# A change to a kernel

A Trainium2 kernel in raw Bass. Each change is traced through the code before it is run; then its result is given, and at the end why.

## The inputs

From the reference program:

~~~python
D_MODEL = 1024
BATCH = 1
SEQ = 128
DEPTH = 1
DEC_BATCH = 1
DEC_SEQ = 512
PAST_LEN = 128
GRID_W = 64
HEAD_DIM = 64
N_HEADS = D_MODEL // 128
N_KV_HEADS = N_HEADS // 4
KV_GROUP = N_HEADS // N_KV_HEADS
ATTN_CH = N_HEADS * HEAD_DIM
KV_CH = N_KV_HEADS * HEAD_DIM
CONV_CH = D_MODEL // 2
CONV_WIDTH = 31
POOL_WINDOWS = (2, 4, 8, 16)
POOL_GROUPS = 4
POOL_CH = D_MODEL // 2
POOL_GROUP_CH = POOL_CH // POOL_GROUPS
FOURIER_HEADS = 4
FOURIER_CH = D_MODEL // 2
FOURIER_HEAD_CH = FOURIER_CH // FOURIER_HEADS
MIX_WIDTH = ATTN_CH + CONV_CH + POOL_CH + FOURIER_CH
IN_COLS = ATTN_CH + 2 * KV_CH + 2 * CONV_CH + POOL_CH + FOURIER_CH
N_EXPERT_GROUPS = 4
EXPERTS_PER_GROUP = 4
N_EXPERTS = N_EXPERT_GROUPS * EXPERTS_PER_GROUP
TOP_K_IN_GROUP = 2
EXPERT_FF = D_MODEL // 4
ROPE_THETA = 10000.0
ROPE_PAIRS_PER_AXIS = HEAD_DIM // 4
Q_BLOCK = 128
EPS = 1e-6
N_MOD = 6
kernel_name = 'hybrid_flow_prefix_trunk_step'
~~~

The reference program's inputs, by name, type and shape:

~~~text
x_prompt: float32 [1, 128, 1024]
x_sample: float32 [1, 512, 1024]
cache_k: float32 [1, 1, 128, 2, 64]
cache_v: float32 [1, 1, 128, 2, 64]
c: float32 [1, 1024]
c_ctx: float32 [1024]
w_ada: float32 [1, 1024, 6144]
b_ada: float32 [1, 6144]
norm_mix: float32 [1, 1024]
norm_ffn: float32 [1, 1024]
w_in: float32 [1, 1024, 2816]
w_out: float32 [1, 2048, 1024]
q_norm: float32 [1, 64]
k_norm: float32 [1, 64]
conv_w: float32 [1, 31, 512]
conv_b: float32 [1, 512]
conv_ln_g: float32 [1, 512]
conv_ln_b: float32 [1, 512]
pool_w: float32 [1, 4, 128, 128]
pool_scale: float32 [1, 512]
router_group_w: float32 [1, 1024, 4]
router_group_b: float32 [1, 4]
router_expert_w: float32 [1, 1024, 16]
router_expert_b: float32 [1, 16]
moe_w_gate: float32 [1, 16, 1024, 256]
moe_w_up: float32 [1, 16, 1024, 256]
moe_w_down: float32 [1, 16, 256, 1024]
final_norm: float32 [1024]
~~~

## The kernel

This version passes the check below. Parts that the changes do not touch are left out, as marked.

~~~python
from contextlib import ExitStack
import numpy as np
import concourse.bass as bass
from concourse import mybir
P = 128
D = 1024
KB = D // P
N_LAT, N_CTX = 512, 128
TOK = N_LAT + N_CTX
TT = TOK // P
LT = N_LAT // P
HEADS, KV, HD = 8, 2, 64
GRP = HEADS // KV
QKV = (HEADS + 2 * KV) * HD
TAPS = 31
HALF = TAPS // 2
CU = HALF + N_LAT + HALF + N_CTX + HALF
CY = N_LAT + HALF + N_CTX
WINDOWS = (2, 4, 8, 16)
PPAD = 8
PU = PPAD + N_LAT + PPAD + N_CTX + PPAD
NE, EPG, NG, FF = 16, 4, 4, 256
CHUNK = 2048
NRAW = 4
EPS = 1e-6
N_ADA = 3 * KB
W_IN = [(0, KB, 768, 256, "u", 0), (0, KB, 1280, 256, "gate", 0), (0, 4, 0, 512, "q", 0), (4, 4, 0, 512, "q", 0), (0, KB, 512, 256, "kv", 0),
        (0, KB, 1024, 256, "u", 2), (0, KB, 1536, 256, "gate", 2), (0, KB, 1792, 256, "pool", 0), (0, KB, 2048, 256, "pool", 2),
        (0, 4, 2304, 512, "fu", 0), (4, 4, 2304, 512, "fu", 0)]
N_WIN = len(W_IN)
WIDE = ("u", "gate", "pool")
HN = N_LAT // 2 + 1
ROW_C, ROW_NMIX, ROW_NFFN, ROW_FIN, ROW_BADA, ROW_CB, ROW_LG, ROW_LB, ROW_PS = 0, 16, 24, 32, 40, 88, 92, 96, 100
N_ROWS = 104
C_ID, C_DCH, C_DPR, C_EDGE, N_CST = 0, 128, 384, 640, 768
R_U, R_TID, R_TRASH, R_E, R_IOTA, R_SUM, N_RT = 0, 128, 133, 136, 152, 168, 188
N_OV = 10
NTILE = NE + N_OV
Q1 = NE // 2
SETS = 3
def build(nc, x_prompt, x_sample, cache_k, cache_v, c, c_ctx, w_ada, b_ada, norm_mix, norm_ffn, w_in, w_out,
# ... lines 42 to 46 left out
    ALU, ACT, AX = mybir.AluOpType, mybir.ActivationFunctionType, mybir.AxisListType
    MUL, ADD, SUB = ALU.mult, ALU.add, ALU.subtract
    STREAM = [("ada", n) for n in range(6)] + [("w_in", 0), ("ada", 6), ("ada", 7), ("w_in", 1)]
# ... lines 50 to 54 left out
    WO_SLOT = [raw_of % NRAW for raw_of in (STREAM.index(("w_in", N_WIN - 2)), STREAM.index(("dft", 0)), STREAM.index(("w_in", N_WIN - 1)), STREAM.index(("ada", N_ADA - 1)))]
    ATT_SLOT, CX_SLOT = WO_SLOT[2], WO_SLOT[3]
    RAW = 16512
    HL = RAW + 32768
    XT = HL + 32768
    R1 = XT + 20480
    R2 = R1 + 40960
    L = R2 + 40960
    SM = L + 40960
    place = [SM]
    def at(name, shape, off, dt=f32):
        return nc.alloc_sbuf_tensor_at(name, [P] + shape, dt, offset=off)
    def small(name, shape, dt=f32):
        n = 4
        for s in shape:
            n *= s
        place[0] += (-place[0]) % 32
        t = at(name, shape, place[0], dt)
        place[0] += n
        return t
# ... lines 75 to 134 left out
    def rsmall(name, shape, dt=f32):
        n = 4
        for s in shape:
            n *= s
        t = at(name, shape, rp[0], dt)
        rp[0] += n + (-n) % 32
        assert rp[0] <= R2 + 40960
        return t
# ... lines 143 to 156 left out
    M_SLOT = [R1 + 8192 * n for n in range(5)] + [R2 + 8192 * n for n in range(4)]
# ... lines 158 to 172 left out
    Y_SLOT = [M_SLOT[n] for n in (0, 1, 2, 6, 7)]
# ... lines 174 to 189 left out
    PS = ctx.enter_context(nc.psum_tensor("ps", [P, 4096], f32))
    def pair(n, w=TOK):
        return PS[:, 1024 * n:1024 * n + w]
    def halves(n):
        return PS[:, 1024 * n:1024 * n + 1024].rearrange("p (h x) -> p h x", h=2)[:, :, 0:TOK // 2]
    def bank(n, a=0, b=512):
        return PS[:, 512 * n + a:512 * n + b]
    def sem(name):
        return ctx.enter_context(nc.semaphore(name))
    def sems(names):
        return [sem(n) for n in names.split()]
    tile_moved = [sem(f"tile_moved{t}") for t in range(TT)]
    raw_in = [sem(f"raw_in{s}") for s in range(NRAW)]
    cst_in, rows_in, tabs_in, poolw_in, cache_in, out_sent, zlist_in, tiles_in, g1_in, rt_in, arow_in = sems(
        "cst_in rows_in tabs_in poolw_in cache_in out_sent zlist_in tiles_in g1_in rt_in arow_in")
    dve_chain, pool_chain = sems("dve_chain pool_chain")
    ones_set, rowsT, vec_made, cond_made, sq_made, var_made, rs_raw, xs_made, xT_ps, xn_made = sems(
        "ones_set rowsT vec_made cond_made sq_made var_made rs_raw xs_made xT_ps xn_made")
    ada_used, ada_clear, a1_made, a1T_ps, gain_made, hf_made, hhi_made, hlo_made = sems(
        "ada_used ada_clear a1_made a1T_ps gain_made hf_made hhi_made hlo_made")
    hi_made, lo_made, win_used, cleared, unit_ps, unit_out, glu_made, conv_made = sems(
        "hi_made lo_made win_used cleared unit_ps unit_out glu_made conv_made")
    qk_sq, qk_var, qk_rsraw, qk_made, pooled_made, arow_step, rows_sent = sems(
        "qk_sq qk_var qk_rsraw qk_made pooled_made arow_step rows_sent")
    sums_ps, mean_read, csq_made, fpq_ps, fpq_made, lnv_made, ln_raw, ln_app, silu_z, cmix_hi, cmix_lo = sems(
        "sums_ps mean_read csq_made fpq_ps fpq_made lnv_made ln_raw ln_app silu_z cmix_hi cmix_lo")
    pm_ps, pm_hi, pm_lo, fm_ps, fm_hi, fm_lo = sems("pm_ps pm_hi pm_lo fm_ps fm_hi fm_lo")
    khi_made, klo_made, v1_made, kT_ps, kT_made = sems("khi_made klo_made v1_made kT_ps kT_made")
    kB_set, qs_hi, qs_lo, qb_ps, qb_made, s_ps, mx_made, tail_made, m_made, st_ps, p_made, pv_step, cx_made = sems(
        "kB_set qs_hi qs_lo qb_ps qb_made s_ps mx_made tail_made m_made st_ps p_made pv_step cx_made")
    rd_made, cn_made, am_hi, am_lo = sems("rd_made cn_made am_hi am_lo")
    wo_hi, wo_lo, wo_used, mo_ps, x2_made = sems(
        "wo_hi wo_lo wo_used mo_ps x2_made")
    h2_gain, h2_made, x2T_ps, x2T_made, lg_ps, wrc_step = sems("h2_gain h2_made x2T_ps x2T_made lg_ps wrc_step")
    gsub_made, gexp_made, A_made, rank_ps, slots_made, hot_made, idx_ps, idx_made, np_made, iota_in = sems(
        "gsub_made gexp_made A_made rank_ps slots_made hot_made idx_ps idx_made np_made iota_in")
    m_in = [sem(f"m_in{n}") for n in range(3 * SETS)]
    hid_made = [sem(f"hid_made{s}") for s in range(SETS)]
    xg_in = [sem(f"xg_in{q}") for q in range(2)]
    y_sent = [sem(f"y_sent{q}") for q in range(2)]
    g_hi, u_hi, gu_split, dh_made, dl_made, xt_ps, xt_hi, xt_lo, gu_ps, sg_made, ht_ps, ht_hi, ht_lo, dn_ps, ys_made, idxc_made = sems(
        "g_hi u_hi gu_split dh_made dl_made xt_ps xt_hi xt_lo gu_ps sg_made ht_ps ht_hi ht_lo dn_ps ys_made idxc_made")
    ya_in = [sem(f"ya_in{t}") for t in range(TT)]
    ya_scaled, x3_made, yo_made = sems("ya_scaled x3_made yo_made")
    wa = w_ada[0].rearrange("(k p) n -> p k n", p=P)
    wi = w_in[0].rearrange("(k p) n -> p k n", p=P)
    wo = w_out[0].rearrange("(k p) n -> p k n", p=P)
    w_g = moe_w_gate[0].rearrange("e (p k) n -> p e k n", p=P)
    w_u = moe_w_up[0].rearrange("e (p k) n -> p e k n", p=P)
    w_d = moe_w_down[0].rearrange("e (f p) n -> p e f n", p=P)
    y_slots = y_rows.rearrange("(p s) n -> p s n", s=NTILE)
    vector_rows = ((ROW_C, c.rearrange("a (r p) -> (a r) p", p=P)),
                   (ROW_C + 8, c_ctx.rearrange("(r p) -> r p", p=P)),
                   (ROW_NMIX, norm_mix.rearrange("a (r p) -> (a r) p", p=P)),
                   (ROW_NFFN, norm_ffn.rearrange("a (r p) -> (a r) p", p=P)),
                   (ROW_FIN, final_norm.rearrange("(r p) -> r p", p=P)),
                   (ROW_BADA, b_ada.rearrange("a (r p) -> (a r) p", p=P)),
                   (ROW_CB, conv_b.rearrange("a (r p) -> (a r) p", p=P)),
                   (ROW_LG, conv_ln_g.rearrange("a (r p) -> (a r) p", p=P)),
                   (ROW_LB, conv_ln_b.rearrange("a (r p) -> (a r) p", p=P)),
                   (ROW_PS, pool_scale.rearrange("a (r p) -> (a r) p", p=P)))
    N_WO = 8
    WO_PART = (2, 3, 0, 1)
    FM_PAIR = (0, 2, 1, 0)
    PM_PAIR = (2, 1, 0, 3)
    def raw_count(n):
        return n % NRAW, 16 * (n // NRAW + 1)
    def wo_count(i):
        s = WO_SLOT[i % NRAW]
        return s, 16 * (len(range(s, len(STREAM), NRAW)) + i // NRAW + 1)
    def wait_raw(eng, what, i):
        s, v = raw_count(STREAM.index((what, i))) if what != "w_out" else wo_count(i)
        eng.wait_ge(raw_in[s], v)
        return raw[s]
    UNITS_OF = [0 if k0 + nk < KB else 2 if what in WIDE else TT for k0, nk, _, _, what, _ in W_IN]
    FIRST_UNIT = [sum(UNITS_OF[:j]) for j in range(N_WIN)]
    N_UNITS = sum(UNITS_OF)
    UNIT_BANK = [0, 2, 4, 0] + [2, 3, 4, 5, 0] + [1, 2, 3, 4, 5] + [0, 2, 4, 0, 2, 4, 0, 2] + [4, 5, 0, 1, 2]
    UNIT_BANKS = [{b, b + 1} if n < 4 or 14 <= n < 22 else {b} for n, b in enumerate(UNIT_BANK)]
    UNIT_WAIT = [max([v + 1 for v in range(u) if UNIT_BANKS[u] & UNIT_BANKS[v]], default=0) for u in range(N_UNITS)]
    def unit_of(what, blk):
        j = [n for n in range(N_WIN) if W_IN[n][4] == what and UNITS_OF[n] and blk - W_IN[n][5] in range(UNITS_OF[n])][0]
        return FIRST_UNIT[j] + blk - W_IN[j][5]
    def wait_lo(eng, j):
        eng.wait_ge(lo_made, j + 1)
    def mixrow(k):
        return mix1[:, k] if k < 4 else mix2[:, k] if k < 8 else mix2[:, k - 8] if k < 12 else mix1[:, k - 8]
    def raw_set(i):
        return i % SETS if isinstance(i, int) else NE % SETS
    def hi_set(i):
        return i % 2 if isinstance(i, int) else 0
    def xt_set(i):
        return i % 2 if isinstance(i, int) else 0
    def set_count(i):
        return i // SETS + 1 if isinstance(i, int) else i - (NE - NE // SETS - 1)
    def load_weights(eng, e, q, m):
        at_e = slice(e, e + 1) if isinstance(e, int) else bass.ds(e, 1)
        src = (w_g, w_u, w_d)[m][:, at_e, :, :].rearrange("p a k n -> p (a k) n")
        eng.dma_start(m_raw[3 * q + m][:, :].rearrange("p (k n) -> p k n", k=KB if m < 2 else 2), src).then_inc(m_in[3 * q + m], 16)
    UNITS = HEADS + KV
    def n_keys(u):
        return 5 if u < HEADS else 1
    def key_count(u, kt):
        return 5 * min(u, HEADS) + max(u - HEADS, 0) + kt
    def slot_count(u, t):
        return LT * min(u, HEADS) + max(u - HEADS, 0) + t
    QB = [("q", 0), ("q", 1), ("q", 2), ("m", 0)]
    for u in range(UNITS):
        QB += [("m", u + 1)] * (u + 1 < UNITS) + [("q", u + 3)] * (u + 3 < UNITS)
    def unit_q(u):
        if u < HEADS:
            return [qs[u % 3][:, t, :, :] for t in range(LT)]
        g = u - HEADS
        return [qc[:, GRP * g + h, :, :] for h in (0, 2, 1, 3)]
    block = ctx.enter_context(nc.Block())
    @block.sync
    def _(sp):
        def chunk(n, src, k):
            s = n % NRAW
            sp.dma_start(raw[s][:, :].rearrange("p (k n) -> p k n", k=k), src).then_inc(raw_in[s], 16)
        def slot_free(n):
            if n < NRAW:
                return
            what, i = STREAM[n - NRAW]
            if what == "ada":
                sp.wait_ge(ada_used, i + 1)
            elif what == "w_in":
                wait_lo(sp, i)
            else:
                sp.wait_ge(fpq_ps, 4)
        def w_out_chunk(i):
            n, cc, s = i // 4, WO_PART[i % 4], WO_SLOT[i % 4]
            if i >= NRAW:
                sp.wait_ge(wo_lo, i - NRAW + 1)
            sp.dma_start(raw[s][:, :].rearrange("p (k n) -> p k n", k=4), wo[:, 4 * cc:4 * cc + 4, n * 512:(n + 1) * 512]).then_inc(raw_in[s], 16)
        for row, src in vector_rows[0:6]:
            sp.dma_start(rows1[row:row + src.shape[0], :], src).then_inc(rows_in, 16)
        sp.wait_ge(rows_in, 16 * 11)
        for t in range(TT):
            sp.dma_start(x[:, t, :], x_sample[0, t * P:(t + 1) * P, :] if t < LT else x_prompt[0]).then_inc(tile_moved[t], 16)
        for n, (what, i) in enumerate(STREAM):
            slot_free(n)
            if what == "ada":
                chunk(n, wa[:, i % KB:i % KB + 1, i // KB * CHUNK:(i // KB + 1) * CHUNK], 1)
            elif what == "w_in":
                k, nk, col, cols = W_IN[i][0:4]
                chunk(n, wi[:, k:k + nk, col:col + cols], nk)
            else:
                chunk(n, dft_d.rearrange("(t p) n -> p t n", p=P), LT)
        sp.wait_ge(qk_made, 1)
        sp.dma_start(new_k[0, 0].rearrange("s h d -> s (h d)"), qkv[:, LT, 512:640]).then_inc(out_sent, 16)
        sp.dma_start(new_v[0, 0].rearrange("s h d -> s (h d)"), qkv[:, LT, 640:768]).then_inc(out_sent, 16)
        wait_lo(sp, N_WIN - 2)
        for cnd in range(2):
            sp.dma_start(frow[cnd:64:32, :], norm_ffn[0].rearrange("(j n) -> j n", j=2)).then_inc(arow_in, 16)
        sp.wait_ge(cleared, 3)
        for g in range(2):
            for cnd in range(2):
                sp.dma_start(brow[cnd:P:32, g, :], b_ada[0, 2 * D + g * CHUNK:2 * D + (g + 1) * CHUNK].rearrange("(j n) -> j n", j=4)).then_inc(arow_in, 16)
        sp.wait_ge(win_used, 2)
        sp.dma_start(ck[:, :], cache_k[0, 0].rearrange("s h d -> s (h d)")).then_inc(cache_in, 16)
        sp.dma_start(cv[:, :], cache_v[0, 0].rearrange("s h d -> s (h d)")).then_inc(cache_in, 16)
        sp.wait_ge(arow_step, 1)
        for g in range(2):
            for cnd in range(2):
                sp.dma_start(mod_rows[cnd, g * CHUNK:(g + 1) * CHUNK].rearrange("(j n) -> j n", j=4), arow[cnd:P:32, g, :]).then_inc(rows_sent, 16)
        sp.wait_ge(unit_ps, N_UNITS)
        sp.dma_start(pool_wt[:, :, :], pool_w[0].rearrange("g c d -> c g d")).then_inc(poolw_in, 16)
        w_out_chunk(0)
        sp.wait_ge(fpq_ps, 4)
        w_out_chunk(1)
        sp.wait_ge(rows_sent, 64)
        sp.wait_ge(pv_step, key_count(UNITS, 0))
        w_out_chunk(2)
        row = mod_rows.rearrange("c (v n) -> c v n", v=4)
        for cnd in range(2):
            sp.dma_start(g1t[:, cnd, :], row[cnd, 0].partition_broadcast(P)).then_inc(g1_in, 16)
        sp.wait_ge(am_lo, 6)
        w_out_chunk(3)
        w_out_chunk(4)
        w_out_chunk(5)
        sp.wait_ge(cmix_lo, 4)
        for cnd in range(2):
            sp.dma_start(sh2t[:, cnd, :], row[cnd, 1].partition_broadcast(P)).then_inc(tiles_in, 16)
            sp.dma_start(gain2t[:, cnd, :], row[cnd, 2].partition_broadcast(P)).then_inc(tiles_in, 16)
        sp.dma_start(fint[:, :], final_norm.partition_broadcast(P)).then_inc(tiles_in, 16)
        sp.dma_start(wr[:, :, 0:4], router_group_w[0].rearrange("(k p) n -> p k n", p=P)).then_inc(rt_in, 16)
        sp.dma_start(wr[:, :, 4:20], router_expert_w[0].rearrange("(k p) n -> p k n", p=P)).then_inc(rt_in, 16)
        sp.dma_start(rt[:, :], rt_d[:, 0:N_RT]).then_inc(rt_in, 16)
        sp.dma_start(rbias[:, 0:4], router_group_b[0].partition_broadcast(P)).then_inc(rt_in, 16)
        sp.dma_start(rbias[:, 4:20], router_expert_b[0].partition_broadcast(P)).then_inc(rt_in, 16)
        w_out_chunk(6)
        w_out_chunk(7)
        sp.wait_ge(mo_ps, 2 * TT)
        sp.dma_start(iota[:, :], rt_d[:, N_RT:N_RT + P]).then_inc(iota_in, 16)
        def store_rows(t):
            sp.wait_ge(h2_made, t + 1)
            sp.dma_start(h2_rows[t * P:(t + 1) * P, :], h2k[t][:, :]).then_inc(tile_moved[t], 16)
        for i in range(SETS):
            for m in range(3):
                load_weights(sp, i, i, m)
            for t in ((0, 1), (2, 3, 4), ())[i]:
                store_rows(t)
        sp.wait_ge(np_made, 1)
        extra = sp.value_load(npi[0:1, 0:1], min_val=1, max_val=N_OV)
        first_e = sp.value_load(tile_e[0:1, NE:NE + 1], min_val=0, max_val=NE - 1)
        for i in range(NE + 2 - SETS):
            if i + SETS <= NE:
                sp.wait_ge(hid_made[raw_set(i)], set_count(i))
                load_weights(sp, i + SETS if i + SETS < NE else first_e, raw_set(i), 0)
                load_weights(sp, i + SETS if i + SETS < NE else first_e, raw_set(i), 1)
            if i >= 1:
                sp.wait_ge(dn_ps, i)
                load_weights(sp, i - 1 + SETS if i - 1 + SETS < NE else first_e, raw_set(i - 1), 2)
        for cnd in range(2):
            sp.dma_start(g2t[:, cnd, :], row[cnd, 3].partition_broadcast(P)).then_inc(g1_in, 16)
        with sp.Fori(0, extra) as r:
            e = sp.value_load(tile_e[0:1, bass.ds(r + (NE + 1), 1)], min_val=0, max_val=NE - 1)
            sp.wait_ge(hid_made[NE % SETS], r + (NE // SETS + 1))
            load_weights(sp, e, NE % SETS, 0)
            load_weights(sp, e, NE % SETS, 1)
            sp.wait_ge(dn_ps, r + (NE + 1))
            load_weights(sp, e, NE % SETS, 2)
        sp.wait_ge(y_sent[1], 16 * Q1)
        sp.wait_ge(y_sent[0], extra * 16 + 16 * Q1)
        for t in range(TT):
            sp.wait_ge(yo_made, t + 1)
            sp.dma_start(y_sample[0, t * P:(t + 1) * P, :] if t < LT else y_prompt[0], yb[t][:, :]).then_inc(tile_moved[t], 16)
        for t in range(TT):
            sp.wait_ge(tile_moved[t], 48)
        sp.wait_ge(rows_sent, 64)
        sp.wait_ge(zlist_in, 16)
        sp.wait_ge(out_sent, 32)
    @block.tensor
    def _(pe):
        pe.wait_ge(cst_in, 16)
        pe.wait_ge(rows_in, 16 * 11)
        idc = cst[:, C_ID:C_ID + P]
        pe.transpose(bank(5, 0, N_ROWS), rows1[0:N_ROWS, :], idc[0:N_ROWS, 0:N_ROWS])
        pe.transpose(bank(5, 128, 128 + 4 * TAPS), rows2[0:4 * TAPS, :], idc[0:4 * TAPS, 0:4 * TAPS]).then_inc(rowsT, 1)
        def transposes():
            for k in range(KB):
                if k == 0:
                    pe.wait_ge(xs_made, TT)
                if k >= 3:
                    pe.wait_ge(xn_made, k - 2)
                for t in range(TT):
                    tr = pe.transpose(pair(k % 3)[:, t * P:(t + 1) * P], xs[:, t, k * P:(k + 1) * P], idc)
                tr.then_inc(xT_ps, 1)
        def ada_chunk(n):
            k, w = n % KB, wait_raw(pe, "ada", n)
            if n == KB:
                pe.wait_ge(ada_clear, 2)
            if n == 2 * KB:
                pe.wait_ge(a1_made, 1)
            for j in range(4):
                mm = pe.matmul(bank(7 if n // KB == 1 else 6)[32 * j:32 * j + 2, :], condT[:, k, :], w[:, 512 * j:512 * (j + 1)], start=(k == 0), stop=(k == KB - 1))
            mm.then_inc(ada_used, 1)
        pe.wait_ge(cond_made, 1)
        pe.wait_ge(ada_clear, 1)
        for n in range(KB):
            ada_chunk(n)
            if n == 4:
                transposes()
        pe.wait_ge(a1_made, 1)
        pe.wait_ge(xn_made, KB)
        for b in range(4):
            tr = pe.transpose(bank(5, b * P, (b + 1) * P), a1q[:, b * P:(b + 1) * P], idc)
        tr.then_inc(a1T_ps, 1)
        def split_mm(out, wh, wl, mh, ml, first, last):
            pe.matmul(out, wh, mh, start=first, stop=False)
            pe.matmul(out, wh, ml, start=False, stop=False)
            return pe.matmul(out, wl, mh, start=False, stop=last)
        for j, (k0, nk, _, cols, what, _) in enumerate(W_IN):
            wait_lo(pe, j)
            hi = w_hi[j % 2][:, :].rearrange("p (k n) -> p k n", k=nk)
            lo = w_lo[j % 2][:, :].rearrange("p (k n) -> p k n", k=nk)
            ends = k0 + nk == KB
            for v in range(2 if what in WIDE else TT):
                u = FIRST_UNIT[j] + v
                if UNIT_WAIT[u] and k0 == 0:
                    pe.wait_ge(unit_out, UNIT_WAIT[u])
                for k in range(nk):
                    first, last = k0 + k == 0, k0 + k == KB - 1
                    if u == 0:
                        pe.wait_ge(hlo_made, k + 1)
                    if what in WIDE:
                        out = halves(UNIT_BANK[u] // 2)
                        wh, wl = hi[:, k, v * P:(v + 1) * P], lo[:, k, v * P:(v + 1) * P]
                        for c in range(2):
                            tok = slice(c * TOK // 2, (c + 1) * TOK // 2)
                            pe.matmul(out[:, c], wh, hT[:, k, 0, tok], start=first, stop=False)
                            pe.matmul(out[:, c], wh, hT[:, k, 1, tok], start=False, stop=False)
                        for c in range(2):
                            tok = slice(c * TOK // 2, (c + 1) * TOK // 2)
                            mm = pe.matmul(out[:, c], wl, hT[:, k, 0, tok], start=False, stop=last)
                    else:
                        tok = slice(v * P, (v + 1) * P)
                        out = bank(UNIT_BANK[u], 0, cols)
                        mm = split_mm(out, hT[:, k0 + k, 0, tok], hT[:, k0 + k, 1, tok], hi[:, k, :], lo[:, k, :], first, last)
                if ends:
                    mm.then_inc(unit_ps, 1)
            if not ends:
                mm.then_inc(win_used, 1)
            for n in range(KB + 2 * j, min(KB + 2 * j + 2, N_ADA)):
                ada_chunk(n)
        pe.wait_ge(unit_out, N_UNITS)
        def over_channels(out, row):
            for a, b in ((0, 512), (512, CY)):
                mm = pe.matmul(out[:, a:b], ones[:, :], row[:, a:b], start=True, stop=True)
            return mm
        table = wait_raw(pe, "dft", 0)[:, :].rearrange("p (t n) -> p t n", t=LT)
        def keys_T(kt):
            if kt == 0:
                pe.wait_ge(arow_step, 3)
            pe.wait_ge(klo_made, kt + 1)
            if kt >= 2:
                pe.wait_ge(kT_made, kt - 1)
            for n in range(4):
                hl, j = n // 2, n % 2
                tr = pe.transpose(bank(6 + kt % 2, n * P, (n + 1) * P), ks[kt % 2][:, hl, j, :, :].rearrange("p a d -> p (a d)").bitcast(f32), ident[:, :])
            tr.then_inc(kT_ps, 1)
        for h in range(4):
            if h == 3:
                pe.wait_ge(fpq_made, 1)
            out = pair((1 + h) % 3, D).rearrange("p (a n) -> p a n", a=2)
            for t in range(LT):
                chans = fu[:, t, h * P:(h + 1) * P]
                pe.matmul(out[:, 0, 0:HN], chans, table[:, t, 0:HN], start=(t == 0), stop=(t == LT - 1))
                pe.matmul(out[:, 1, 0:HN - 2], chans, table[:, t, HN:N_LAT], start=(t == 0), stop=(t == LT - 1))
            for part in range(2):
                mm = pe.matmul(out[:, part, HN:HN + P], fu[:, LT, h * P:(h + 1) * P], cst[:, C_DPR + part * P:C_DPR + (part + 1) * P], start=True, stop=True)
            mm.then_inc(fpq_ps, 1)
            if h == 0:
                pe.wait_ge(arow_step, 1)
                for g in range(2):
                    for b in range(4):
                        tr = pe.transpose(bank(6 + g, b * P, (b + 1) * P), arow[:, g, b * P:(b + 1) * P], ident[:, :])
                tr.then_inc(arow_step, 1)
            else:
                keys_T(2 * h - 2)
                keys_T(2 * h - 1)
        for h in range(4):
            pe.wait_ge(fpq_made, (3, 3, 4, 4)[h])
            if h == 3:
                pe.wait_ge(fm_lo, 1)
            out = pair(FM_PAIR[h])
            for a, b in ((0, N_LAT), (N_LAT, TOK)):
                pe.matmul(out[:, a:b], cst[:, C_DCH:C_DCH + P], fpq[:, h, 0, a:b], start=True, stop=False)
                mm = pe.matmul(out[:, a:b], cst[:, C_DCH + P:C_DCH + 2 * P], fpq[:, h, 1, a:b], start=False, stop=True)
            mm.then_inc(fm_ps, 1)
        pe.wait_ge(poolw_in, 16)
        pe.wait_ge(pooled_made, 1)
        for g in range(4):
            if g < 3:
                pe.wait_ge(fm_lo, g + 2)
            else:
                pe.wait_ge(kT_made, 6)
            out = pair(PM_PAIR[g])
            pe.matmul(out[:, 0:N_LAT], pool_wt[:, g, :], pool_u[:, g, PPAD:PPAD + N_LAT], start=True, stop=True)
            pe.matmul(out[:, N_LAT:TOK], pool_wt[:, g, :], pool_u[:, g, 2 * PPAD + N_LAT:2 * PPAD + TOK], start=True, stop=True).then_inc(pm_ps, 1)
        pe.wait_ge(pm_lo, 1)
        def to_rows(what, u):
            n = QB.index((what, u))
            if n:
                pe.wait_ge(qb_made, n)
            pe.wait_ge(qs_lo, (u if u < 3 else u + 1) + 1 if u < HEADS else 4) if what == "q" else pe.wait_ge(m_made, u + 1)
            for j, q in enumerate(unit_q(u)):
                tr = pe.transpose(bank(5, j * P, (j + 1) * P), q.rearrange("p a d -> p (a d)").bitcast(f32), ident[:, :])
            tr.then_inc(qb_ps, 1)
        def scores(u, t):
            n = slot_count(u, t)
            pe.wait_ge(qb_made, QB.index(("q", u)) + 1)
            if n >= 2:
                pe.wait_ge(mx_made, n - 1)
            if u < HEADS:
                g, q = u // GRP, qT[u % 4][:, t * P:(t + 1) * P]
                if u and t == 0:
                    pe.wait_ge(tail_made, u)
                pe.matmul(bank(2, t * P, (t + 1) * P), q, kH[:, g, 512:640], start=True, stop=True)
                mm = pe.matmul(bank(n % 2), q, kH[:, g, 0:512], start=True, stop=True)
            else:
                g = u - HEADS
                for j in range(GRP):
                    mm = pe.matmul(bank(n % 2, j * P, (j + 1) * P), qT[u % 4][:, j * P:(j + 1) * P], kH[:, g, 640:768], start=True, stop=True)
            mm.then_inc(s_ps, 1)
        def scores_T(u, kt):
            n = key_count(u, kt)
            g, key = (u // GRP, kt * P) if u < HEADS else (u - HEADS, 5 * P)
            if kt == 0:
                pe.wait_ge(qb_made, QB.index(("m", u)) + 1)
            if n >= 2:
                pe.wait_ge(p_made, n - 1)
            pe.matmul(bank(3 + n % 2), kH[:, g, key:key + P], qT[u % 4][:, :], start=True, stop=False)
            pe.matmul(bank(3 + n % 2), kB[:, g, key:key + P], qT2[u % 2][:, :], start=False, stop=True).then_inc(st_ps, 1)
        def values(u, kt):
            n = key_count(u, kt)
            pe.wait_ge(p_made, n + 1)
            if kt == 0 and u >= 2:
                pe.wait_ge(cx_made, u - 1)
            out = bank(6 + u % 2)
            if u < HEADS:
                o = u % 2
                mm = pe.matmul(out, v1[:, kt, u // GRP, o:o + 2, :].rearrange("p a d -> p (a d)"), pb[n % 6][:, :], start=(kt == 0), stop=(kt == 4))
            else:
                for o in range(2):
                    half = slice(o * 256, (o + 1) * 256)
                    mm = pe.matmul(out[:, half], v1[:, 5, u - HEADS, o:o + 2, :].rearrange("p a d -> p (a d)"), pb[n % 6][:, half], start=True, stop=True)
            mm.then_inc(pv_step, 1)
        for u in range(3):
# ... lines 600 to 623 left out
        def rows_T(t):
            pe.wait_ge(x2_made, TT + t + 1)
            if t == 2 or t == 3:
                pe.wait_ge(x2T_made, t - 1)
            out = pair((2, 3, 2, 3, 0)[t], D)
            for k in range(KB):
                tr = pe.transpose(out[:, k * P:(k + 1) * P], x[:, t, k * P:(k + 1) * P], ident[:, :])
            tr.then_inc(x2T_ps, 1)
        def logits(a, b):
            pe.wait_ge(x2T_made, b)
            for h in range(2):
                for j in range(4):
                    k = 4 * h + j
                    mm = pe.matmul(pair(1)[32 * j:32 * j + 32, a * P:b * P], wrc[:, k, a // LT, :], x2T[:, k, a * P:b * P], start=(h == 0), stop=(h == 1))
            mm.then_inc(lg_ps, 1)
        def logits_by_token(t):
            return pe.matmul(bank(4, 20 * t, 20 * t + 20), lgT[:, t * P:(t + 1) * P], rt[:, R_SUM:R_SUM + 20], start=True, stop=True)
        for i in range(N_WO):
            n, cc = i // 4, WO_PART[i % 4]
# ... lines 643 to 669 left out
            if i == 5:
                pe.wait_ge(wrc_step, 1)
                pe.matmul(bank(5, 0, 40), ones[:, :], shs[:, :, :].rearrange("p c n -> p (c n)"), start=True, stop=True).then_inc(wrc_step, 1)
        for t in range(2, TT):
            rows_T(t)
# ... lines 675 to 683 left out
        used = AA[:, :, :, :].rearrange("p t g e -> p (t g e)")
        pe.matmul(bank(1, 0, TT * NE), rt[:, R_U:R_U + P], used, start=True, stop=True)
        pe.matmul(bank(1, 128, 128 + TT * NE), ones[:, :], used, start=True, stop=True).then_inc(rank_ps, 1)
        pe.wait_ge(hot_made, 1)
        for n in range(2 * TT):
            a, t = n // TT, n % TT
            mm = pe.matmul(bank(0, 0, NTILE + 2), lane_hot[:, a, t, :], tile_row[:, a, t, :], start=(n == 0), stop=(n == 2 * TT - 1))
        mm.then_inc(idx_ps, 1)
        def tokens(i, q, count):
            pe.wait_ge(xg_in[q], count)
            if not isinstance(i, int) or i >= 2:
                pe.wait_ge(xt_lo, i)
            out = pair(3 if isinstance(i, int) and i == 1 else 0, D)
            if isinstance(i, int) and i == 0:
                pe.wait_ge(idx_made, 1)
            rows = xg[q][:, :].rearrange("p (c k) -> p k c", k=KB)
            for k in range(KB):
                tr = pe.transpose(out[:, k * P:(k + 1) * P], rows[:, k], ident[:, :])
            tr.then_inc(xt_ps, 1)
        def gate_up(i):
            q, s = hi_set(i), raw_set(i)
            pe.wait_ge(gu_split, i * 2 + 2)
            pe.wait_ge(xt_lo, i + 1)
            out = bank(2 + q)
            for k in range(KB):
                pe.matmul(out, xt_h[q][:, k, :], gu_hi[q][:, k, :], start=(k == 0), stop=False)
                for u in range(2):
                    pe.matmul(out[:, u * FF:(u + 1) * FF], xt_h[q][:, k, :], gu_lo[s][u][:, k, :], start=False, stop=False)
                mm = pe.matmul(out, xt_l[q][:, k, :], gu_hi[q][:, k, :], start=False, stop=(k == KB - 1))
            mm.then_inc(gu_ps, 1)
        def hidden_T(i):
            pe.wait_ge(hid_made[raw_set(i)], set_count(i))
            if not isinstance(i, int) or i >= 1:
                pe.wait_ge(ht_lo, i)
            for f in range(2):
                tr = pe.transpose(bank(4, f * P, (f + 1) * P), hid[:, f * P:(f + 1) * P], ident[:, :])
            tr.then_inc(ht_ps, 1)
        def down(i):
            q, s = hi_set(i), raw_set(i)
            pe.wait_ge(ht_lo, i + 1)
            pe.wait_ge(dl_made, i + 1)
            if not isinstance(i, int) or i >= 1:
                pe.wait_ge(ys_made, i)
            for f in range(2):
                for n in range(2):
                    half = slice(n * 512, (n + 1) * 512)
                    mm = split_mm(bank(6 + n), ht_h[q][:, f, :], ht_l[q][:, f, :], d_hi[q][:, f, half], d_lo[s][:, f, half], f == 0, f == 1)
            mm.then_inc(dn_ps, 1)
# ... lines 732 to 750 left out
    def _(act):
        act.dma_start(cst[:, C_ID:C_ID + P], cst_d[:, C_ID:C_ID + P]).then_inc(cst_in, 16)
        for row, src in vector_rows[6:10]:
            act.dma_start(rows1[row:row + src.shape[0], :], src).then_inc(rows_in, 16)
        act.dma_start(rows2[0:4 * TAPS, :], conv_w[0].rearrange("w (r p) -> (w r) p", p=P)).then_inc(rows_in, 16)
        act.dma_start(cst[:, P:N_CST], cst_d[:, P:N_CST]).then_inc(tabs_in, 16)
        act.wait_ge(vec_made, 1)
# ... lines 758 to 767 left out
        def split_hi(j):
            if j >= 2:
                if UNITS_OF[j - 2] == 0:
                    act.wait_ge(win_used, 1 if j - 2 < 8 else 2)
                else:
                    act.wait_ge(unit_ps, FIRST_UNIT[j - 2] + UNITS_OF[j - 2])
            act.activation(w_hi[j % 2][:, :], wait_raw(act, "w_in", j)[:, :], ACT.Copy).then_inc(hi_made, 1)
# ... lines 775 to 818 left out
        def keys_out(kt):
            act.wait_ge(kT_ps, kt + 1)
            act.activation(kH[:, :, kt * P:(kt + 1) * P], bank(6 + kt % 2, 0, 256).rearrange("p (j s) -> p j s", j=KV), ACT.Copy)
            act.activation(kB[0:HD, :, kt * P:(kt + 1) * P], bank(6 + kt % 2, 256, 512)[0:HD, :].rearrange("p (j s) -> p j s", j=KV), ACT.Copy).then_inc(kT_made, 1)
# ... lines 823 to 825 left out
        def key_high(kt):
            ksrc = ck[:, :] if kt == 0 else qkv[:, kt - 1, 512:640]
            if kt >= 2:
                act.wait_ge(kT_ps, kt - 1)
            act.activation(ks[kt % 2][:, 0, :, :, :], ksrc.rearrange("p (j d) -> p j d", j=KV).unsqueeze(2).broadcast_to([P, KV, 2, HD]),
                           ACT.Copy).then_inc(khi_made, 1)
        def spectrum(h):
            act.wait_ge(fpq_ps, h + 1)
            got = pair((1 + h) % 3, D).rearrange("p (a n) -> p a n", a=2)
            act.activation(fpq[:, h, 0, 0:HN], got[:, 0, 0:HN], ACT.Copy)
            act.activation(fpq[:, h, 1, 1:HN - 1], got[:, 1, 0:HN - 2], ACT.Copy)
            act.activation(fpq[:, h, 0, HN:N_LAT], got[:, 0, HN - 2:0:-1], ACT.Copy)
            act.activation(fpq[:, h, :, N_LAT:TOK], got[:, :, HN:HN + P], ACT.Copy)
            act.activation(fpq[:, h, 1, HN:N_LAT], got[:, 1, HN - 3::-1], ACT.Copy, scale=-1.0).then_inc(fpq_made, 1)
# ... lines 840 to 856 left out
        def queries_hi(u):
            if u >= 3:
                act.wait_ge(qb_ps, QB.index(("m", u - 3)) + 1)
            act.activation(qs[u % 3][:, :, 0, :], qkv[:, 0:LT, u * HD:(u + 1) * HD], ACT.Copy).then_inc(qs_hi, 1)
        def rows_out(what, u):
            act.wait_ge(qb_ps, QB.index((what, u)) + 1)
            act.activation((qT[u % 4] if what == "q" else qT2[u % 2])[:, :], bank(5), ACT.Copy).then_inc(qb_made, 1)
        def probs(u, kt):
            n = key_count(u, kt)
            act.wait_ge(st_ps, n + 1)
            if n >= 6:
                act.wait_ge(pv_step, n - 5)
            act.activation(pb[n % 6][:, :], bank(3 + n % 2), ACT.Exp, scale=HD ** -0.5).then_inc(p_made, 1)
# ... lines 870 to 884 left out
        def attn_hi(e):
            act.wait_ge(cn_made, e + 1)
            if e < 4:
                act.activation(mix1[:, e, 0, 0:N_LAT], cx[:, :], ACT.Copy).then_inc(am_hi, 1)
            else:
                g = e - 4
                act.activation(mix1[:, 2 * g:2 * g + 2, 0, N_LAT:TOK], cxp[g][:, :].rearrange("p (b q) -> p b q", b=2), ACT.Copy).then_inc(am_hi, 1)
# ... lines 892 to 952 left out
        def silu(blk):
            act.wait_ge(ln_app, blk + 1)
            for a, b, o in ((0, N_LAT, 0), (N_LAT, TOK, HALF)):
                act.activation(zc[blk][:, a:b], cy[:, blk, a + o:b + o], ACT.Silu, bias=vec[:, ROW_LB + blk:ROW_LB + blk + 1],
                               scale=vec[:, ROW_LG + blk:ROW_LG + blk + 1]).then_inc(silu_z, 1)
# ... lines 958 to 962 left out
        def square(n, t):
            act.wait_ge(x2_made, TT * n + t + 1)
            if n or t >= 2:
                act.wait_ge(sq_made, TT + TT * n + t - 1)
            act.activation(sq_out[(TT * n + t) % 2][:, :], x[:, t, n * 512:(n + 1) * 512], ACT.Square, accum_out=ss[:, TT * n + t:TT * n + t + 1]).then_inc(sq_made, 1)
        def root(a, b, count):
            act.wait_ge(var_made, count)
            act.activation(rs_x[:, a:b], var_x[:, a:b], ACT.Sqrt).then_inc(rs_raw, 1)
        def rows_out_T(t):
            act.wait_ge(x2T_ps, t + 1)
            act.activation(x2T[:, :, t * P:(t + 1) * P], pair((2, 3, 2, 3, 0)[t], D).rearrange("p (k n) -> p k n", k=KB), ACT.Copy).then_inc(x2T_made, 1)
        def logits_out(n, a, b):
            act.wait_ge(lg_ps, n)
            act.activation(lgT[:, a * P:b * P], pair(1)[:, a * P:b * P], ACT.Copy).then_inc(x2T_made, 1)
# ... lines 977 to 995 left out
        def gate_up_hi(i, u):
            q, s = hi_set(i), raw_set(i)
            act.wait_ge(m_in[3 * s + u], 16 * set_count(i))
            act.activation(gu_hi[q][:, :, u * FF:(u + 1) * FF], m_raw[3 * s + u][:, :].rearrange("p (k n) -> p k n", k=KB),
                           ACT.Copy).then_inc((g_hi, u_hi)[u], 1)
        def down_hi(i):
            q, s = hi_set(i), raw_set(i)
            act.wait_ge(m_in[3 * s + 2], 16 * set_count(i))
            act.activation(d_hi[q][:, :, :].rearrange("p f n -> p (f n)"), m_raw[3 * s + 2][:, :], ACT.Copy).then_inc(dh_made, 1)
# ... lines 1005 to 1017 left out
        def tokens_hi(i):
            act.wait_ge(xt_ps, i + 1)
            act.activation(xt_h[xt_set(i)][:, :, :].rearrange("p k n -> p (k n)"), pair(3 if isinstance(i, int) and i == 1 else 0, D), ACT.Copy).then_inc(xt_hi, 1)
        def silu_gate(i):
            act.wait_ge(gu_ps, i + 1)
            act.activation(sg[:, :], bank(2 + hi_set(i), 0, FF), ACT.Silu).then_inc(sg_made, 1)
        def hidden_hi(i):
            act.wait_ge(ht_ps, i + 1)
            act.activation(ht_h[hi_set(i)][:, :, :].rearrange("p f n -> p (f n)"), bank(4, 0, FF), ACT.Copy).then_inc(ht_hi, 1)
        def out_rows(i):
            q = i % 2 if isinstance(i, int) else 0
            act.wait_ge(dn_ps, i + 1)
            if not isinstance(i, int):
                act.wait_ge(y_sent[0], i * 16 - 16 * (NE - Q1))
            elif i >= 2:
                act.wait_ge(y_sent[q], 16 * (i // 2))
            act.activation(ys[q][:, :], pair(3, D), ACT.Copy).then_inc(ys_made, 1)
            act.wait_ge(ys_made, i + 1)
            at_i = slice(i, i + 1) if isinstance(i, int) else bass.ds(i, 1)
            act.dma_start(y_slots[:, at_i, :].rearrange("p a n -> p (a n)"), ys[q][:, :]).then_inc(y_sent[q], 16)
# ... lines 1038 to 1063 left out
        def scale_first(t):
            act.wait_ge(ya_in[t], 32)
            act.activation(ya[t][:, :], ya[t][:, :], ACT.Copy, scale=gates[:, 0, t:t + 1]).then_inc(ya_scaled, 1)
        def roots(n, b):
            act.wait_ge(var_made, 4 + n)
            act.activation(rs_x[:, 3 * n:b], var_x[:, 3 * n:b], ACT.Sqrt).then_inc(rs_raw, 1)
# ... lines 1070 to 1082 left out
    def _(pool):
        def link(ins, n=[0]):
            ins.then_inc(pool_chain, 1)
            n[0] += 1
            pool.wait_ge(pool_chain, n[0])
# ... lines 1088 to 1098 left out
        for g, w in enumerate(WINDOWS):
# ... lines 1100 to 1111 left out
            assert a <= PPAD and b >= PU - PPAD
            for q, (e, left) in enumerate(((PPAD, True), (PPAD + N_LAT, False), (2 * PPAD + N_LAT, True), (2 * PPAD + TOK, False))):
                n = w // 2
                e0 = e if left else e - n
# ... lines 1116 to 1136 left out
        def gather(i):
            pool.indirect_dma_start(xg[i % 2][:, :], None, h2_rows, bass.IndirectOffsetOnAxis(ap=idx[:, i:i + 1], axis=0)).then_inc(xg_in[i % 2], 16)
# ... lines 1139 to 1163 left out
    def _(dve):
        def link(ins, n=[0]):
            ins.then_inc(dve_chain, 1)
            n[0] += 1
            dve.wait_ge(dve_chain, n[0])
        def newton(y, v, tmp):
            link(dve.tensor_tensor(tmp, y, y, MUL))
            link(dve.tensor_tensor(tmp, tmp, v, MUL))
            link(dve.tensor_scalar(tmp, tmp, -0.5, 1.5, MUL, ADD))
            link(dve.tensor_tensor(y, y, tmp, MUL))
        def refine(y, v, tmp):
            link(dve.reciprocal(y, y))
            newton(y, v, tmp)
# ... lines 1177 to 1190 left out
        def split_lo(j):
            dve.wait_ge(hi_made, j + 1)
            dve.tensor_tensor(w_lo[j % 2][:, :], raw[raw_count(STREAM.index(("w_in", j)))[0]][:, :], w_hi[j % 2][:, :].bitcast(f32), SUB).then_inc(lo_made, 1)
# ... lines 1194 to 1201 left out
        def modulate(k):
            if k >= 2:
                dve.wait_ge(hlo_made, k - 1)
            for cnd, (a, b) in enumerate(((0, N_LAT), (N_LAT, TOK))):
                ins = dve.tensor_scalar(hf[k % 2][:, a:b], xn[:, k, a:b], gain1[:, k, cnd:cnd + 1], mods[:, k, cnd:cnd + 1], MUL, ADD)
            ins.then_inc(hf_made, 1)
# ... lines 1208 to 1213 left out
        def glu(blk):
            dve.wait_ge(unit_out, unit_of("gate", blk) + 1)
            link(dve.tensor_tensor(cu[:, blk, HALF:HALF + N_LAT], cu[:, blk, HALF:HALF + N_LAT], gate_s[blk % 2][:, 0:N_LAT], MUL))
            dve.tensor_tensor(cu[:, blk, 2 * HALF + N_LAT:2 * HALF + TOK], cu[:, blk, 2 * HALF + N_LAT:2 * HALF + TOK],
                              gate_s[blk % 2][:, N_LAT:TOK], MUL).then_inc(glu_made, 1)
        taps = [(blk, i) for blk in range(4) for i in range(TAPS)]
        def conv(count):
            for _ in range(count):
                blk, i = taps.pop(0)
                w = tapw[:, 4 * i + blk:4 * i + blk + 1]
# ... lines 1224 to 1237 left out
        def squares_sum():
            for t in range(TT):
                dve.wait_ge(qk_sq, t + 1)
                link(dve.tensor_reduce(ss_qk[:, 10 * t:10 * t + 10], qsq[t][:, :].rearrange("p (h d) -> p h d", d=HD), AX.X, ADD))
            dve.tensor_scalar(ss_qk[:, :], ss_qk[:, :], 1.0 / HD, EPS, MUL, ADD).then_inc(qk_var, 1)
# ... lines 1243 to 1325 left out
        def queries_lo(u):
            dve.wait_ge(qs_hi, u + 1 if u < 3 else u + 2)
            dve.tensor_tensor(qs[u % 3][:, :, 1, :], qkv[:, 0:LT, u * HD:(u + 1) * HD], qs[u % 3][:, :, 0, :].bitcast(f32), SUB).then_inc(qs_lo, 1)
# ... lines 1329 to 1343 left out
        def negated(u):
            m = ss_qk[:, 4 * u:4 * u + 4]
            if u < HEADS:
                m, hi, lo = m.unsqueeze(2), qs[u % 3][:, :, 1, 0:1], qs[u % 3][:, :, 1, 1:2]
            else:
                m = m.rearrange("p (o b) -> p o b", o=2).unsqueeze(3)
                rows = qc[:, GRP * (u - HEADS):GRP * (u - HEADS) + GRP, 1, 0:2].rearrange("p (b o) x -> p o b x", o=2)
                hi, lo = rows[:, :, :, 0:1], rows[:, :, :, 1:2]
            link(dve.tensor_scalar(hi, m, -1.0, None, MUL))
            dve.scalar_tensor_tensor(out=lo, in0=m, scalar=-1.0, in1=hi.bitcast(f32), op0=MUL, op1=SUB).then_inc(m_made, 1)
        def width(e):
            return N_LAT if e < 4 else 256
        def inverse(e, half):
            dve.wait_ge(cx_made, 2 * e + 2 if e < 4 else e + 5)
            cols = slice(half * width(e) // 2, (half + 1) * width(e) // 2)
            d = dn if e < 4 else dnp[e - 4]
            dve.reciprocal(d[:, cols], d[:, cols]).then_inc(rd_made, 1)
        def normal(e):
            dve.wait_ge(rd_made, 2 * e + 2)
            c, d = (cx, dn) if e < 4 else (cxp[e - 4], dnp[e - 4])
            dve.tensor_tensor(c[:, :], c[:, :], d[:, :], MUL).then_inc(cn_made, 1)
        def attn_lo(e):
            dve.wait_ge(am_hi, e + 1)
            if e < 4:
                hi, lo, src = mix1[:, e, 0, 0:N_LAT], mix1[:, e, 1, 0:N_LAT], cx[:, :]
            else:
                g = e - 4
                hi, lo = (mix1[:, 2 * g:2 * g + 2, hl, N_LAT:TOK] for hl in range(2))
                src = cxp[g][:, :].rearrange("p (b q) -> p b q", b=2)
            dve.tensor_tensor(lo, src, hi.bitcast(f32), SUB).then_inc(am_lo, 1)
# ... lines 1374 to 1446 left out
        def mixed(n, t):
            dve.wait_ge(mo_ps, TT * n + t + 1)
            half = slice(n * 512, (n + 1) * 512)
            b = bank((2 + 5 * n + t) % 8)
            link(dve.tensor_tensor(b, b, g1t[:, 0 if t < LT else 1, half], MUL))
            dve.tensor_tensor(x[:, t, half], x[:, t, half], b, ADD).then_inc(x2_made, 1)
        def variance(a, b):
            dve.wait_ge(sq_made, 2 * TT + b)
            link(dve.tensor_tensor(ss[:, a:b], ss[:, a:b], ss[:, TT + a:TT + b], ADD))
            dve.tensor_scalar(var_x[:, a:b], ss[:, a:b], 1.0 / D, EPS, MUL, ADD).then_inc(var_made, 1)
        def modulated(t):
            cnd = 0 if t < LT else 1
            dve.wait_ge(h2_gain, t + 1)
            dve.scalar_tensor_tensor(out=h2k[t][:, :], in0=h2k[t][:, :], scalar=rs_x[:, t:t + 1], in1=sh2t[:, cnd, :], op0=MUL, op1=ADD).then_inc(h2_made, 1)
        def gained(t):
            dve.wait_ge(wo_used, 6)
            dve.tensor_tensor(h2k[t][:, :], x[:, t, :], gain2t[:, 0 if t < LT else 1, :], MUL).then_inc(h2_gain, 1)
# ... lines 1464 to 1494 left out
        def first_of(dst, flags):
            link(dve.scalar_tensor_tensor(out=flags[:, :, :], in0=flags[:, :, :], scalar=-16.0, in1=rt[:, R_E:R_E + EPG].unsqueeze(1).broadcast_to([P, TT, EPG]), op0=MUL, op1=ADD))
            link(dve.tensor_reduce(top[:, :], flags[:, :, :], AX.X, ALU.min))
            link(dve.tensor_tensor(dst[:, :, :], flags[:, :, :], wide(top), ALU.is_equal))
        def wide(v, n=4):
            return v[:, 0:TT].unsqueeze(2).broadcast_to([P, TT, n])
# ... lines 1501 to 1590 left out
        def gate_up_lo(i, u):
            q, s = hi_set(i), raw_set(i)
            dve.wait_ge((g_hi, u_hi)[u], i + 1)
            dve.tensor_tensor(gu_lo[s][u][:, :, :], m_raw[3 * s + u][:, :].rearrange("p (k n) -> p k n", k=KB),
                              gu_hi[q][:, :, u * FF:(u + 1) * FF].bitcast(f32), SUB).then_inc(gu_split, 1)
        def tokens_lo(i):
            q = xt_set(i)
            dve.wait_ge(xt_hi, i + 1)
            dve.tensor_tensor(xt_l[q][:, :, :].rearrange("p k n -> p (k n)"), pair(3 if isinstance(i, int) and i == 1 else 0, D),
                              xt_h[q][:, :, :].rearrange("p k n -> p (k n)").bitcast(f32), SUB).then_inc(xt_lo, 1)
        def hidden(i):
            dve.wait_ge(sg_made, i + 1)
            dve.tensor_tensor(hid[:, :], sg[:, :], bank(2 + hi_set(i), FF, 2 * FF), MUL).then_inc(hid_made[raw_set(i)], 1)
        def hidden_lo(i):
            q = hi_set(i)
            dve.wait_ge(ht_hi, i + 1)
            dve.tensor_tensor(ht_l[q][:, :, :].rearrange("p f n -> p (f n)"), bank(4, 0, FF),
                              ht_h[q][:, :, :].rearrange("p f n -> p (f n)").bitcast(f32), SUB).then_inc(ht_lo, 1)
        def down_lo(i):
            q, s = hi_set(i), raw_set(i)
            dve.wait_ge(dh_made, i + 1)
            dve.tensor_tensor(d_lo[s][:, :, :].rearrange("p f n -> p (f n)"), m_raw[3 * s + 2][:, :],
                              d_hi[q][:, :, :].rearrange("p f n -> p (f n)").bitcast(f32), SUB).then_inc(dl_made, 1)
# ... lines 1614 to 1638 left out
        def combine(t):
            cnd = 0 if t < LT else 1
            dve.wait_ge(g1_in, 64)
            dve.wait_ge(ya_scaled, t + 1)
            link(dve.scalar_tensor_tensor(out=ya[t][:, :], in0=yb[t][:, :], scalar=gates[:, 1, t:t + 1], in1=ya[t][:, :], op0=MUL, op1=ADD))
            link(dve.tensor_tensor(ya[t][:, :], ya[t][:, :], g2t[:, cnd, :], MUL))
            dve.tensor_tensor(x[:, t, :], x[:, t, :], ya[t][:, :], ADD).then_inc(x3_made, 1)
        def variances(n, b):
            dve.wait_ge(sq_made, 3 * TT + b)
            dve.tensor_scalar(var_x[:, 3 * n:b], ss[:, 3 * n:b], 1.0 / D, EPS, MUL, ADD).then_inc(var_made, 1)
        def factors(n, b):
            dve.wait_ge(rs_raw, 4 + n)
            refine(rs_x[:, 3 * n:b], var_x[:, 3 * n:b], nw[:, 3 * n:b])
        def finish(t):
            dve.scalar_tensor_tensor(out=yb[t][:, :], in0=x[:, t, :], scalar=rs_x[:, t:t + 1], in1=fint[:, :], op0=MUL, op1=MUL).then_inc(yo_made, 1)
# ... lines 1654 to 1699 left out
_INS = ['x_prompt', 'x_sample', 'cache_k', 'cache_v', 'c', 'c_ctx', 'w_ada', 'b_ada', 'norm_mix', 'norm_ffn', 'w_in',
# ... lines 1701 to 1703 left out
_OUTS = [(1, N_CTX, D), (1, N_LAT, D), (1, 1, N_CTX, KV, HD), (1, 1, N_CTX, KV, HD)]
def kernel(**inputs):
# ... lines 1706 to 1710 left out
    for name, a in [(n, inputs[n]) for n in _INS] + list(tables.items()):
        a = np.ascontiguousarray(a)
        arrays[f"in_{name}_dram"] = a
        args.append(nc.dram_tensor(f"in_{name}_dram", a.shape, mybir.dt.from_np(a.dtype), kind="ExternalInput").ap())
    for i, shape in enumerate(_OUTS):
        args.append(nc.dram_tensor(f"out_{i}_dram", shape, mybir.dt.float32, kind="ExternalOutput").ap())
    for name, shape, dt in (("mod_rows", (2, 4 * D), mybir.dt.float32), ("h2_rows", (TOK + P, D), mybir.dt.float32),
                            ("y_rows", (P * NTILE, D), mybir.dt.float32)):
        args.append(nc.dram_tensor(name, shape, dt, kind="Internal").ap())
# ... lines 1720 to 1723 left out
~~~

## The check

Each version is built for the chip and then run in the instruction-level simulator with its race detector on. The run must end, and the outputs must be finite and agree with the reference within bounds. A version can fail by a data race, a semaphore race, a deadlock, NaN or inf, wrong values, a read of memory that it has not written, or a refusal by the build. The simulator fills memory that was never written with NaN and refuses most reads of bytes that still belong to an earlier tile. The race detector takes semaphore waits and drains, with what follows from them, as order. Queue order serves between TensorE's matmuls and transposes, except in the row-tile case below; on another engine it does not order a compute instruction's write after an earlier compute instruction's read, whatever the distance. It also counts as data races, when nothing orders them, two engines on one PSUM bank and 32-partition quadrant, reads included; two matmuls from different row tiles of one tiling mode into one bank and quadrant; and two Pool instructions in which different Q7 cores both read or both write the same 16 partitions, the cores being counted from each operand's start partition. A wait on an engine's compute instruction covers its earlier compute instructions. Most reads of SBUF or PSUM bytes last written under another tensor's name are refused, padding included.

## Change 1, to the kernel above

~~~diff
--- before.py
+++ after.py
@@ -324,7 +324,6 @@
             sp.dma_start(raw[s][:, :].rearrange("p (k n) -> p k n", k=4), wo[:, 4 * cc:4 * cc + 4, n * 512:(n + 1) * 512]).then_inc(raw_in[s], 16)
         for row, src in vector_rows[0:6]:
             sp.dma_start(rows1[row:row + src.shape[0], :], src).then_inc(rows_in, 16)
-        sp.wait_ge(rows_in, 16 * 11)
         for t in range(TT):
             sp.dma_start(x[:, t, :], x_sample[0, t * P:(t + 1) * P, :] if t < LT else x_prompt[0]).then_inc(tile_moved[t], 16)
         for n, (what, i) in enumerate(STREAM):
@@ -427,6 +426,10 @@
         idc = cst[:, C_ID:C_ID + P]
         pe.transpose(bank(5, 0, N_ROWS), rows1[0:N_ROWS, :], idc[0:N_ROWS, 0:N_ROWS])
         pe.transpose(bank(5, 128, 128 + 4 * TAPS), rows2[0:4 * TAPS, :], idc[0:4 * TAPS, 0:4 * TAPS]).then_inc(rowsT, 1)
+        def busy_first(count, b):
+            for n in range(count):
+                pe.matmul(bank(b, 256, 384), idc, idc, start=True, stop=True)
+        busy_first(26, 0)
         def transposes():
             for k in range(KB):
                 if k == 0:
@@ -449,6 +452,8 @@
         pe.wait_ge(ada_clear, 1)
         for n in range(KB):
             ada_chunk(n)
+            if n < 4:
+                busy_first(4, 0)
             if n == 4:
                 transposes()
         pe.wait_ge(a1_made, 1)
@@ -456,6 +461,7 @@
         for b in range(4):
             tr = pe.transpose(bank(5, b * P, (b + 1) * P), a1q[:, b * P:(b + 1) * P], idc)
         tr.then_inc(a1T_ps, 1)
+        busy_first(10, 4)
         def split_mm(out, wh, wl, mh, ml, first, last):
             pe.matmul(out, wh, mh, start=first, stop=False)
             pe.matmul(out, wh, ml, start=False, stop=False)
~~~

### Trace

1. The diff, hunk by hunk.
 - Hunk 1 removes `sp.wait_ge(rows_in, 16 * 11)` before the five `x` loads on sync.
 - Hunk 2 defines `busy_first(count, b)`, fp32 matmuls of `idc` by `idc` into `bank(b, 256, 384)`, and issues 26 into bank 0 after the `rowsT` transposes.
 - Hunk 3 adds four more into bank 0 after each of `ada_chunk(0)` to `ada_chunk(3)`.
 - Hunk 4 adds ten into bank 4 after `tr.then_inc(a1T_ps, 1)`.
 - No semaphore is incremented by any added instruction.

2. Who still waits on `rows_in`? Sync posts 6 DMAs; scalar posts 4 plus `rows2`, so 11 × 16 = 176. TensorE keeps `pe.wait_ge(rows_in, 16 * 11)`. The value is reached without sync's wait, so no count changes and no wait starves.

3. Could the `x` or raw loads now hit bytes that the row loads still write? The placement of `rows1` and `rows2` is left out. The removed wait ordered those loads only after arrival of the rows, never after the TensorE transposes that read `rows1` and `rows2`. If `x` or raw slots 0 to 3 overlaid these tensors, the loads would already race with those reads in the passing version. An overlap is thus excluded by the passing result. `x` and raw have their own loads and their own semaphores, `tile_moved[t]` and `raw_in[s]`.

4. Does later sync work lose an order over the row loads? The first reused slot is stream entry 4, which runs `sp.wait_ge(ada_used, 1)`. That increment comes from a TensorE matmul issued behind TensorE's own wait for 176, so the row loads are ordered before everything from there on. Only `x` and the first four raw loads are newly free, and step 3 covers them.

5. Operands of the added matmuls. `idc = cst[:, C_ID:C_ID + P]` is [128,128]; both operands share a dtype, K = 128, M = 128, N = 128, and the output is 512 bytes inside one 2 KiB bank. `pe.wait_ge(cst_in, 16)` covers the DMA of exactly these columns. The second scalar DMA into `cst` writes `cst[:, P:N_CST]`, columns 128 to 767, so it misses them. The products are a finite identity.

6. Bank 0, first 26 plus 16 matmuls. Do other engines touch bank 0 then? The `rowsT` result is in bank 5, and ada chunks 0 to 7 accumulate in bank 6. The first printed use of pair 0 is transpose k = 0, issued at n == 4, after the last bank 0 filler (n = 3). Its readers need `xT_ps`, incremented behind that transpose. Filler and transpose are on TensorE with full row tiles: queue order suffices for the write after write. The statistics lines 758 to 767 are left out; whether they use PSUM scratch is not visible.

7. Does filler between ada chunks spoil accumulation? Chunk k uses `start=(k == 0)` on bank 6. The Trainium skill's PSUM page says that a first matmul clears bits only over the bank containing its output and the quadrants written. `start=True` in bank 0 therefore leaves bank 6's open group alone. The filler increments nothing, so `ada_used` still counts once per chunk.

8. Bank 4, ten matmuls. Pair 2 (banks 4 and 5) held transposes k = 2 and k = 5. Are their readers finished? `pe.wait_ge(xn_made, KB)` stands before the `a1q` transposes, and `xn_made` is the signal by which pairs are released for rewriting (`k - 2`). So all eight reads are over. Whoever waits on `a1T_ps` reads bank 5, not 4, so the filler is in another bank. The semaphore sits on the transpose before the filler, hence no delay in its meaning.

9. Next user of bank 4: unit 2, `UNIT_BANK[2] = 4`, columns 0:320 of each half. `UNIT_WAIT[2]` is 0, but the writer is TensorE again. Its first matmul has `start=True` at k = 0, clearing the bank and overwriting columns 256:320. Columns 320:384 keep filler bits, unused by this unit; units 12 and 22, which later use bank 4, also open with `start=True`. Unit 0 in banks 0 and 1 does the same over bank 0's leftovers.

10. Is `idc` still intact at hunk 4? The `a1q` transposes read it directly before, and `cst` columns 128 on stay live until the Fourier products. No printed line writes `cst` again. A writer released by `a1T_ps` would be needed for trouble, and the printed lines show none.

11. Weighing. No wait loses a producer, no group is cleared, and values are overwritten before use. The riskiest access is the filler in bank 4, beside the readers of pair 2; `pe.wait_ge(xn_made, KB)` closes it. The remaining doubt is unseen early PSUM use of bank 0. The forecast is a pass.

Verdict before the run: it passes the check (chance of passing: 88 in 100).

### Result

The version passed the check. It also gave the right result on a Trainium2 chip.

## Why change 1 passed

A near version failed with a data race:

~~~text
PsumBankConflict: PSUM bank conflict (core 0): DVE READ(ps) and the earlier PE WRITE(ps) both use PSUM bank 5, partitions 0-31, and nothing orders them: the earlier instruction is PE instruction #11 and engine DVE is only synchronized with PE instructions through #2.
Prior Instruction I-578 :  PE Matmult out=[dt.float32@ps_set+2816:[[4096, 128], [1, 128]]] in=[dt.float32@cst_82_set:[[768, 128], [1, 128]], dt.float32@cst_82_set:[[768, 128], [1, 128]]] start_tensor_calc=True stop_tensor_calc=True tile_size=(128, 128) tile_position=(0, 0) 
[cut]
~~~

From that version to this one:

~~~diff
--- before.py
+++ after.py
@@ -430,5 +430,5 @@
             for n in range(count):
                 pe.matmul(bank(b, 256, 384), idc, idc, start=True, stop=True)
-        busy_first(26, 5)
+        busy_first(26, 0)
         def transposes():
             for k in range(KB):
@@ -454,5 +454,5 @@
             ada_chunk(n)
             if n < 4:
-                busy_first(4, 5)
+                busy_first(4, 0)
             if n == 4:
                 transposes()
~~~

The easiest place to break is the first filler batch, issued directly behind the `rowsT` transposes. Those leave their result in bank 5: columns 0:104 and 128:252. Another engine reads it after `rowsT`, while TensorE goes on with 26 matmuls that wait on nothing. `busy_first(26, 0)` keeps it right: the writes go to bank 0, whose first printed other use is the k = 0 transpose on TensorE itself, with readers behind `xT_ps`.

The near version had `busy_first(26, 5)`. Its message names a PE write at `ps_set+2816`, which is 5 × 512 + 256, so columns 256:384 of bank 5, against a DVE read of the same bank. DVE is synchronized only through PE #2, the transpose that increments `rowsT`; #11 is the ninth filler. The DVE instruction is likely the copy of the transposed rows; its line is not printed. The columns are disjoint, yet the PSUM page states that two engines collide by bank and 32-partition quadrant, not by address, and that the chip raises an error. The message applies the same rule.

The bank 4 fillers are safe because `pe.wait_ge(xn_made, KB)` precedes them and the `a1T_ps` readers use bank 5.

The trace in hindsight. The forecast was right. Step 6 decided it: it puts the `rowsT` result in bank 5 and the 26 + 16 fillers in bank 0, though it never says that a filler in bank 5 would collide with the reader of `rowsT`. The last step ranks bank 4 as riskiest; the near run shows the sharper edge at the first batch. Step 9's "units 12 and 22, which later use bank 4" is incomplete: units 6, 16 and 19 use it too, and all begin with a start matmul. Its "Columns 320:384 keep filler bits" is false: by the PSUM page the start matmul clears the written bits over the whole 2 KiB bank in the quadrants written, so those columns keep only the filler's data, which does no harm. Step 3 infers the placement of `rows1` and `rows2` from the earlier pass, as those lines are left out. The result settles that doubt for the simulator, and step 6's doubt about unseen early use of bank 0.

To carry over. When filler matmuls are added behind a TensorE result that another engine is about to read, check that their PSUM bank differs from that result's bank; disjoint columns do not help, and a wait on the earlier matmul does not cover the fillers.
